# A change to a kernel

A Trainium2 kernel in raw Bass. Each change is traced through the code before it is run; then its result is given, and at the end why.

## The inputs

From the reference program:

~~~python
D_MODEL = 1024
BATCH = 1
SEQ = 256
DEPTH = 2
RET_HEADS = 4
RET_DK = 256
RET_DV = 512
RET_CHUNK = 128
MLA_HEADS = 8
MLA_NOPE = 128
MLA_ROPE = 64
MLA_V = 128
MLA_Q_RANK = 256
MLA_KV_RANK = 256
ATTN_Q_BLOCK = 128
MOBA_HEADS = 16
MOBA_DH = D_MODEL // MOBA_HEADS
MOBA_BLOCK = 256
MOBA_TOPK = 3
MOBA_Q_CHUNK = 32
ROPE_THETA = 10000.0
LN_EPS = 1e-5
RMS_EPS = 1e-6
NEG = -1e30
DN_ALPHA = (2.0 * DEPTH) ** 0.25
DN_BETA = (8.0 * DEPTH) ** -0.25
N_EVEN = (DEPTH + 1) // 2
N_ODD = DEPTH // 2
RET_W = RET_HEADS * RET_DV
MLA_W = MLA_HEADS * MLA_V
MOBA_W = MOBA_HEADS * MOBA_DH
EVEN_SPLITS = (RET_HEADS * RET_DK, RET_HEADS * RET_DK, RET_W, RET_W,
               MLA_Q_RANK, MLA_KV_RANK, MLA_ROPE, MLA_W)
EVEN_IN = sum(EVEN_SPLITS)
ODD_SPLITS = (MOBA_W, MOBA_W, MOBA_W, MOBA_W)
ODD_IN = sum(ODD_SPLITS)
DEPTH_2 = 1
CHUNK = 64
ATT_HEADS = 8
ATT_HEAD_DIM = 64
ATT_WIDTH = ATT_HEADS * ATT_HEAD_DIM
N_PREV_CHUNKS = 8
BAND_CHUNKS = N_PREV_CHUNKS + 1
SSD_CONV = 4
def setup_inputs(seed=0):
    out = dict(first_inputs(seed))
    for name, value in second_inputs(seed + 1).items():
        if name != "x":
            out[name + "_2"] = value
    return out
def setup_inputs(seed=0):
    import zlib
    import numpy as np
    out = dict(_drawn_inputs(seed))
    spreads = {}
    factors = {'q_norm_even': 8.0, 'kv_norm_even': 8.0, 'rel_bias_2': 8.0, 'conv_b_2': 6.454}
    for name, (base, spread) in spreads.items():
        noise = np.random.default_rng([zlib.crc32(name.encode()), seed]).standard_normal(out[name].shape)
        drawn = base * np.exp(spread * noise) if base else spread * noise
        out[name] = __import__('jax').numpy.asarray(drawn.astype(out[name].dtype))
    for name, factor in factors.items():
        out[name] = (out[name] * factor).astype(out[name].dtype)
    return out
~~~

## The kernel

This version passes the check below. Parts that the changes do not touch are left out, as marked.

~~~python
from contextlib import ExitStack
import numpy as np
import concourse.bass as bass
from concourse import mybir
F32 = mybir.dt.float32
F32R = mybir.dt.float32r
I32 = mybir.dt.int32
ALU = mybir.AluOpType
ACT = mybir.ActivationFunctionType
AX = mybir.AxisListType.X
P = 128
S = 256
D = 1024
T = S // P
KD = D // P
NCOL = 512
# ... lines 17 to 21 left out
MLA_HEADS, NOPE, ROPE = 8, 128, 64
MOBA_HEADS, DH = 16, 64
BAND_HEADS = 8
SSD_HEADS, SSD_P, SSD_N, SSD_G = 16, 64, 128, 2
CONV_DIM = 1536
CONV_TILES = CONV_DIM // P
# ... lines 28 to 33 left out
C_ID, C_TRI, C_ONES, C_MASK = 0, 128, 256, 384
C_QN, C_KVN, C_LNG, C_LNB, C_MIX, C_MLP, C_SSDN = 768, 770, 772, 788, 804, 812, 820
C_CONV = 829
C_DT, C_A, C_SKIP = 889, 905, 921
C_END = 937
# ... lines 39 to 45 stand in the diff
REST = 3
# ... lines 47 to 49 left out
def shape_tables():
    i = np.arange(P)
    table = np.zeros((P, C_QN), np.float32)
# ... lines 53 to 68 left out
def angle_table(positions):
    i = np.arange(P)
    table = np.zeros((P, E_END), np.float32)
# ... lines 72 to 75 left out
    table[:, E_FROPE] = np.tile(np.float32(1.0) / np.power(np.float32(10000.0), half), P // (ROPE // 2))
# ... lines 77 to 90 left out
    def __init__(self, chunk, src, nk, k0, cols, order=None, rows=0):
        self.chunk, self.src, self.nk, self.k0, self.cols = chunk, src, nk, k0, cols
# ... lines 93 to 104 left out
class Chunk:
    def __init__(self, number, layout, acts, width, epilogue, **info):
        self.n, self.layout, self.acts, self.width, self.epilogue = number, layout, acts, width, epilogue
# ... lines 108 to 113 stand in the diff
        c = Chunk(len(chunks), layout, acts, width, epilogue, **info)
        chunks.append(c)
        return c
    def rows(ap, k0, nk, c0, cols):
        return ap[k0 * P:(k0 + nk) * P, c0:c0 + cols].rearrange("(k p) n -> p k n", p=P)
    def load(c, ap, k0, nk, c0, cols=NCOL, order=None, acts_k0=None, src=None, width=None):
# ... lines 120 to 128 left out
    def step(*s):
        steps.append(s)
# ... lines 131 to 208 left out
        after = []
# ... lines 210 to 267 left out
    (_, first), (_, second), v_end = steps[at:]
# ... lines 269 to 295 left out
    rows_pieces = {}
# ... lines 297 to 339 left out
    step("mix_rows", rows_pieces["out"])
# ... lines 341 to 347 stand in the diff
    step("mix_end", rows_pieces["dt"].n + 2)
    c_dt = rows_pieces["dt"].chunk
    step("dt_copy", c_dt)
    for n in range(3):
        c = chunk("feat", "x", NCOL, "conv_in", dst=4 * n)
        load(c, w["w_in_2"], 0, 4, SX + n * NCOL)
# ... lines 354 to 359 stand in the diff
        load(c, w["w_in_2"], 4, 4, SX + n * NCOL)
# ... lines 361 to 376 left out
        c.pieces[0].full = True
# ... lines 378 to 394 left out
    def second_out(k0, n, nk=4):
# ... lines 396 to 435 left out
def build(nc, w, out):
    chunks, pieces, steps = plan(w)
# ... lines 438 to 440 left out
        if p and p.chunk.n not in order:
            order[p.chunk.n] = len(order)
    down = [c for c in chunks if c.acts == "ff"]
    turn = 0
    for c in sorted(chunks, key=lambda c: order[c.n]):
        if c in down:
            c.pair, c.turn = 2 + down.index(c), None
        elif c.info.get("aside"):
            c.pair, c.turn = 2, None
        else:
# ... lines 451 to 462 stand in the diff
        def sb(name, shape, dt=F32):
            return ctx.enter_context(nc.sbuf_tensor(name, shape, dt))
        def sem(name):
            return ctx.enter_context(nc.semaphore(name))
        cst = sb("cst", [P, C_END])
# ... lines 468 to 471 left out
        res = sb("res", [P, T, D])
        x_hi = sb("x_hi", [P, KD, S], F32R)
        x_lo = sb("x_lo", [P, KD, S], F32R)
# ... lines 475 to 480 left out
        R3 = sb("R3", [P, 4096])
        tmp = sb("tmp", [P, 2048])
# ... lines 483 to 485 left out
        gated = sb("gated", [P, 2, S])
        half_neg_t = sb("half_neg", [P, 1])
        ssd_c = sb("ssd_c", [P, 10, 2 * SSD_HEADS])
# ... lines 489 to 494 stand in the diff
            pass
        cat2_hi = sb("cat2_hi", [P, 16, S], F32R)
        cat2_lo = sb("cat2_lo", [P, 16, S], F32R)
        zb = sb("zb", [P, 4096])
        acc = ctx.enter_context(nc.psum_tensor("acc", [P, 4, 2, 512], F32))
        aux = acc[:, 2:4].rearrange("p a b n -> p (a b) n")
        ident = cst[:, C_ID:C_ID + P]
        tri = cst[:, C_TRI:C_TRI + P]
        ones = cst[:, C_ONES:C_ONES + P]
        causal = cst[:, C_MASK:C_MASK + 3 * P]
        decay = tmp[:, 0:RET_HEADS * 3 * P].rearrange("p (h n) -> p h n", h=RET_HEADS)
        region = {"R1": R1, "R2": R2, "R3": R3, "zb": zb}
        ln_g_col, ln_b_col = cst[:, C_LNG:C_LNG + 16], cst[:, C_LNB:C_LNB + 16]
# ... lines 508 to 513 stand in the diff
                "cat2": (cat2_hi, cat2_lo), "ff": (cat2_hi, cat2_lo)}
        q_pe = R2[:, 0:1024].rearrange("p (g s) -> p g s", g=4)
        k_pe = R2[:, 1024:1280].rearrange("p (g s) -> p g s", g=1)
        bias = zb[:, 2048:4096].rearrange("p (h n) -> p h n", h=BAND_HEADS)
        conv_in = R2[:, 0:CONV_TILES * (S + 3)].rearrange("p (c s) -> p c s", c=CONV_TILES)
# ... lines 519 to 531 left out
        names = ("tables_landed", "decay_landed", "x_landed", "early_landed", "raw_rest0", "raw_rest1", "warm_ready", "x_lo_last", "gb_landed", "bias_landed",
# ... lines 533 to 539 left out
                 "rows_var", "rows_rstd", "rows_half", "rows_done", "rows_turned", "rows_hi", "rows_lo", "normed_hi", "normed_lo", "pool_own", "dve_own", "act_own", "pe_own",
                 "conv_first", "conv_read", "conv_tanh", "dt_copied", "dt_summed", "dt_exp_in", "dt_exp", "dt_ln_in", "dt_ln", "a_ready", "cum_turned", "cums_ready",
# ... lines 542 to 548 stand in the diff
        block = ctx.enter_context(nc.Block())
# ... lines 550 to 557 left out
            def wait(self):
                self.eng.wait_ge(sems[self.last[0]], self.last[1])
# ... lines 560 to 576 left out
        def weights_of(p):
            def tiles(low, b):
                return [b[:, place(p, k * p.cols, low):place(p, k * p.cols, low) + p.cols] for k in range(p.nk)]
            return [tiles(low, b) for low, b in enumerate(room_of(p))]
# ... lines 581 to 649 left out
        def hi_prep(eng, own, n):
            hi_first(eng, own, n)
            hi_rest(eng, own, n)
# ... lines 653 to 683 left out
        MLA_COPIES = 4 + 1 + 1 + 1 + 4 + 2
        MOBA_COPIES = MLA_COPIES + 6
        late = set()
        for s0, s1, s2 in zip(steps, steps[1:], steps[2:]):
            if s0[0] == "piece" and s1[0] == "mlp_split":
# ... lines 689 to 695 stand in the diff
        TURNS = {("ssd", 0): 0, "mlp": 4}
        Z_READS = max(c.read_count for c in chunks if c.epilogue == "silu_tok")
# ... lines 698 to 719 left out
        by = lambda e, f=None: [c.read_count for c in chunks if c.epilogue == e and (f is None or f(c))]
        GATE_READS = by("silu_feat", lambda c: True)
# ... lines 722 to 728 stand in the diff
                r, width, c0 = i
                if r == "R1" and width == 2048:
                    return R1[:, :].rearrange("p (t n) -> p t n", t=T)[:, :, c0:c0 + NCOL]
                if width == 2048:
                    return region[r][:, :].rearrange("p (t n) -> p t n", t=T)[:, :, c0:c0 + NCOL]
                base = (c0 // 2048) * 2048 if width == 1024 else 2048
                v = region[r][:, base:base + T * width].rearrange("p (t n) -> p t n", t=T)
                return v[:, :, c0 - base:c0 - base + c.width]
            r, c0 = i
            return region[r][:, c0:c0 + 1024].rearrange("p (b n) -> p b n", b=2)
        @block.sync
        def _(sp):
# ... lines 741 to 744 left out
            def swap(c):
                pr, m = rot_products(rot_n[c.n]), 1 if c.width == P else 4
                sp.wait_ge(*due("acc_read_act", c.read_count))
                for q in range(4):
                    sp.dma_start(pr[32 * (q ^ 1):32 * (q ^ 1) + 32, 1, 0:m, :], pr[32 * q:32 * q + 32, 0, 0:m, :]).then_inc(rot_swapped[rot_n[c.n] % 2], 16)
            for p in loading:
# ... lines 751 to 758 left out
                elif n == 3:
                    sp.dma_start(cst[:, :], w["tables"]).then_inc(sems["tables_landed"], 16)
                elif n == 6:
                    sp.dma_start(res[:, :, :], w["x"].rearrange("(t p) n -> p t n", p=P)).then_inc(sems["x_landed"], 16)
# ... lines 763 to 771 left out
                for i, src in enumerate(p.srcs):
                    dst = raw[:, p.slot, i * per:(i + 1) * per]
                    if len(src.shape) == 3:
                        dst = dst.rearrange("p (a b) -> p a b", a=src.shape[1])
                    if n < 2 and i:
                        if n == 0:
                            load_x_T(1)
                        sp.dma_start(dst, src).then_inc(sems[f"raw_rest{n}"], 16)
                        continue
                    sp.dma_start(dst, src).then_inc(raw_landed[p.slot], 16)
            for t in range(T):
                for h in range(2):
# ... lines 784 to 787 left out
                    sp.dma_start(out[t * P:(t + 1) * P, h * NCOL:(h + 1) * NCOL], tmp[:, o:o + NCOL]).then_inc(sems["out_landed"], 16)
            sp.wait_ge(*due("out_landed", 64))
        @block.tensor
        def _(pe):
# ... lines 792 to 823 left out
            def keep_busy(bank, count):
                for _ in range(count):
                    ins = pe.matmul(bank[:, 0:S], ident, cst[:, 0:S], start=True, stop=True)
                own(ins)
# ... lines 828 to 861 left out
            def products_of(p, ks):
                c = p.chunk
                hi, lo = acts[c.acts]
# ... lines 865 to 873 left out
                wh, wl = weights_of(p)
# ... lines 875 to 881 left out
                for k in ks:
# ... lines 883 to 889 left out
                    if c.layout == "tok":
                        for t in range(T):
                            o = acc[:, c.pair, t, 0:p.cols]
                            xh, xl = hi[:, ka, t * P:(t + 1) * P], lo[:, ka, t * P:(t + 1) * P]
# ... lines 894 to 911 left out
            def products_of_tokens(p, t, k0=0, k1=4):
                c = p.chunk
                hi, lo = acts[c.acts]
                wh, wl = weights_of(p)
                o = acc[:, c.pair, t, 0:p.cols]
                for k in range(k0, k1):
# ... lines 918 to 921 left out
                    xh, xl = hi[:, ka, t * P:(t + 1) * P], lo[:, ka, t * P:(t + 1) * P]
# ... lines 923 to 931 left out
            def last_columns(p, h):
                c = p.chunk
                hi, lo = acts[c.acts]
                wh, wl = weights_of(p)
                cs = slice(h * S, (h + 1) * S)
                o = acc[:, down[0].pair, h, 0:S]
                for k in range(p.nk):
                    ka = p.k0 % 16 + k
                    xh, xl = hi[:, ka, P:2 * P], lo[:, ka, P:2 * P]
                    pe.matmul(o, xh, wh[k][:, cs], start=k == 0, stop=False)
                    pe.matmul(o, xh, wl[k][:, cs], start=False, stop=False)
                    ins = pe.matmul(o, xl, wh[k][:, cs], start=False, stop=k == p.nk - 1)
                own(ins, "piece_used" if h else "tokens_used")
# ... lines 945 to 958 stand in the diff
                            for j in range(4):
                                k = 4 * h + j
                                ins = pe.matmul(acc[32 * j:32 * j + 32, c.pair, 0, ts], w_hi[:, p.home, place(p, 0, 0) + 32 * k:place(p, 0, 0) + 32 * k + 32].bitcast(F32), x[:, k, ts].bitcast(F32),
                                                start=(h == 0 and x is hi), stop=(h > 0 and x is lo), skip_group_check=True)
                else:
# ... lines 964 to 972 stand in the diff
                        ins = pe.matmul(o, lo[:, p.k0 + k, ts], wh[k], start=False, stop=stop)
                if t:
# ... lines 975 to 992 stand in the diff
                c = p.chunk
                if t == 0 and p is c.pieces[0]:
                    before = by_turn[c.turn - 2]
                    pe.wait_ge(*due("acc_read_" + before.reader, before.read_count))
# ... lines 997 to 1007 left out
            def mlp_turn(half):
# ... lines 1009 to 1011 left out
                pe.wait_ge(*due("acc_read_dve", SSD_READS[half]))
# ... lines 1013 to 1040 left out
            for s in steps:
# ... lines 1042 to 1052 left out
                elif kind == "turn_rows":
# ... lines 1054 to 1063 stand in the diff
                        pe.wait_ge(*due("rot_ready", 4))
# ... lines 1065 to 1076 left out
                elif kind == "ret_values":
                    h = i
                    pe.wait_ge(*due("ret_decayed", h + 1))
                    pe.wait_ge(*due("acc_read_act", 4))
# ... lines 1081 to 1104 left out
                elif kind == "scores":
# ... lines 1106 to 1108 left out
                    if a == 0:
                        pe.wait_ge(*due("ret_lo", 8))
                        pe.wait_ge(*due("acc_read_act", MLA_COPIES - 4))
                        pe.wait_ge(*due("rope_ready", 2))
                    if a == 4:
                        pe.wait_ge(*due("acc_read_act", MLA_COPIES - 2))
                    if a == 8:
                        pe.wait_ge(*due("rope_ready", 4))
# ... lines 1117 to 1123 stand in the diff
                    blocks = ((0, 0, P), (P, P, S))
# ... lines 1125 to 1157 left out
                elif kind == "values" and i < 8:
# ... lines 1159 to 1162 left out
                    else:
                        pe.wait_ge(*due("acc_read_act", MLA_COPIES))
# ... lines 1165 to 1170 left out
                elif kind == "values" and i % 2:
                    a = i - 1
                    u = UNIT[a]
# ... lines 1174 to 1180 stand in the diff
                        v, h0 = R3[:, 2048:3072].rearrange("p (t n) -> p t n", t=T), a - 24
# ... lines 1182 to 1257 left out
        def _(act):
            own = Own(act, "act_own")
            def turned_hi(t0, gain, hi, signal):
                for b in range(4):
                    act.wait_ge(*due("normed_turned", t0 + b + 1))
                    for f in range(2):
                        k = 2 * b + f
# ... lines 1265 to 1291 stand in the diff
                if kind == "piece":
# ... lines 1293 to 1310 left out
                elif kind == "wide_first":
# ... lines 1312 to 1314 left out
                    own(act.activation(hi, r, ACT.Copy), "wide_first")
                elif kind == "wide_hi":
# ... lines 1317 to 1334 stand in the diff
                    for b in range(2 * i, 2 * i + 2):
# ... lines 1336 to 1354 left out
                    own(act.activation(trig[:, i, :, :], trig[:, i, :, :], ACT.Sin), "trig_ready")
# ... lines 1356 to 1365 stand in the diff
                    elif c.epilogue == "rotate" and rot_n[c.n] >= 4:
                        n = rot_n[c.n]
                        act.wait_ge(*due("piece_used", c.pieces[-1].n + 1))
# ... lines 1369 to 1377 left out
                    elif c.epilogue == "keep_ranks":
                        act.wait_ge(*due("piece_used", c.pieces[-1].n + 1))
# ... lines 1380 to 1392 stand in the diff
                        if m == 2:
# ... lines 1394 to 1399 left out
                    elif c.epilogue == "relu2":
                        n = c.info["dst"]
                        act.wait_ge(*due("piece_used", c.pieces[-1].n + 1))
                        if n:
                            act.wait_ge(*due("acc_read_dve", c.read_count - 1))
                        own(act.activation(tmp[:, 0:1024].rearrange("p (b n) -> p b n", b=2), a2, ACT.Relu), "relu_ready")
                        act.wait_ge(*due("acc_read_dve", c.read_count))
                        if n >= 4:
                            act.wait_ge(*due("piece_used", ff2_used[n - 4]))
# ... lines 1409 to 1441 left out
                elif kind == "gate":
# ... lines 1443 to 1445 left out
                    if u == 8:
                        act.wait_ge(*due("acc_read_dve", Y_READS[0]))
                    if u == 16:
                        act.wait_ge(*due("acc_read_dve", Y_READS[1]))
                    own(act.activation(acts[b][0][:, tile, :], gated[:, u % 2, :], ACT.Copy), "cat_hi_ready")
                elif kind == "final":
                    act.wait_ge(*due("acc_read_dve", FINAL_READS))
# ... lines 1453 to 1498 left out
        def _(dve):
# ... lines 1500 to 1509 left out
            def low_prep(n):
                low_first(n)
                low_rest(n)
# ... lines 1513 to 1563 left out
                own(dve.scalar_tensor_tensor(v, v, DN_ALPHA, acc[:, last_two[m].chunk.pair, t, :], ALU.mult, ALU.add), "acc_read_dve" if t else None)
# ... lines 1565 to 1570 left out
            def first_norm(t):
                dve.wait_ge(*due("gb_landed", 32))
                for h in range(2):
                    o, hs = t * D + h * NCOL, slice(h * NCOL, (h + 1) * NCOL)
# ... lines 1575 to 1582 left out
                own(dve.scalar_tensor_tensor(v, v, DN_ALPHA, acc[:, last_out[m].chunk.pair, t, :], ALU.mult, ALU.add), "acc_read_dve" if t else None)
# ... lines 1584 to 1591 left out
                own(dve.tensor_scalar(stats[:, 36 + t:37 + t], mv[:, 1:2], LN_EPS, None, ALU.add), "mix_var")
# ... lines 1593 to 1597 left out
            def row_normed(t):
                dve.wait_ge(*due("mix_rstd", t + 1))
                for h in range(2):
                    o = t * D + h * NCOL
                    own(dve.scalar_tensor_tensor(res[:, t, h * NCOL:(h + 1) * NCOL], tmp[:, o:o + NCOL], stats[:, 44 + t:45 + t],
                                                 R2[:, D + h * NCOL:D + (h + 1) * NCOL], ALU.mult, ALU.add), "mix_row")
            def row_mean_square(t):
# ... lines 1605 to 1615 stand in the diff
                dve.wait_ge(*due("rows_hi", 2 * t + h + 1))
                o = x_lo[:, 4 * h:4 * h + 4, t * P:(t + 1) * P]
                own(dve.tensor_tensor(o, aux[:, 2 * t + h, :].rearrange("p (k s) -> p k s", k=4),
                                      x_hi[:, 4 * h:4 * h + 4, t * P:(t + 1) * P].bitcast(F32), ALU.subtract), "rows_lo")
            def turned_lo(gain, hi, lo, hi_name, hi_base, signal):
                for b in range(4):
                    dve.wait_ge(*due(hi_name, hi_base + b + 1))
                    for f in range(2):
                        k = 2 * b + f
                        ins = dve.scalar_tensor_tensor(lo[:, k, :], aux[:, b, f * S:(f + 1) * S], gain[:, k:k + 1],
                                                       hi[:, k, :].bitcast(F32), ALU.mult, ALU.subtract)
                    own(ins, signal)
# ... lines 1628 to 1633 stand in the diff
                dve.wait_ge(*due("cb_read", 1))
                own(dve.tensor_tensor(seg[:, i % 2], seg[:, i % 2], cb[:, b, g:g + 1, :].to_broadcast([P, 8, P]), ALU.mult), "m_ready")
            def finish(i):
                b, g = i // 2, i % 2
                dve.wait_ge(*due("y_near", i + 1))
# ... lines 1639 to 1645 stand in the diff
            held_low = None
            for at, s in enumerate(steps):
# ... lines 1648 to 1671 left out
                elif kind == "epi":
                    c = i
                    a2 = acc[:, c.pair, :, :]
                    if c.epilogue == "rotate":
                        n = rot_n[c.n]
                        if n < 4:
                            dve.wait_ge(*due("piece_used", c.pieces[-1].n + 1))
                            dve.wait_ge(*due("trig_ready", c.info["table"] + 1))
# ... lines 1680 to 1690 left out
                    elif c.epilogue.startswith("silu"):
                        dve.wait_ge(*due("piece_used", c.pieces[-1].n + 1))
                        dve.wait_ge(*due("tanh_ready", tanh_n[c.n]))
                        o = epi_dst(c)
                        own(dve.scalar_tensor_tensor(o, o, 1.0, a2, ALU.add, ALU.mult), "acc_read_dve")
                    elif c.pieces[-1].by_tokens:
                        dve.wait_ge(*due("piece_used", c.pieces[-2].n + 1))
# ... lines 1698 to 1707 left out
                        dve.wait_ge(*due("piece_used", len(pieces)))
# ... lines 1709 to 1711 left out
                        own(dve.tensor_tensor_reduce(probs.rearrange("p a n -> p (a n)")[:, D:D + S], v, v, 1.0 / D, stats[:, 42:43], ALU.mult, ALU.add, stats[:, 37:38]),
# ... lines 1713 to 1718 stand in the diff
                        if c.acts == "ff":
                            for t in range(T):
                                own(dve.scalar_tensor_tensor(r[:, t], a2[:, t], mlp_scale[:, t:t + 1], r[:, t], ALU.mult, ALU.add), "acc_read_dve" if t else None)
                        else:
# ... lines 1723 to 1731 stand in the diff
                        n = c.info["dst"]
                        dve.wait_ge(*due("piece_used", c.pieces[-1].n + 1))
# ... lines 1734 to 1761 left out
                elif kind == "rank_spread":
                    dve.wait_ge(*due("ranks_spread", 1))
                    dve.wait_ge(*due("acc_read_act", 5))
# ... lines 1765 to 1829 left out
                elif kind == "gate":
# ... lines 1831 to 1836 left out
                    if u < 16:
                        g = R1[:, u * S:(u + 1) * S] if u < 8 else R1[:, 2048 + (u - 8) * S:2048 + (u - 7) * S]
                        if u == 0 or u == 8:
                            dve.wait_ge(*due("acc_read_dve", GATE_READS[u // 8]))
                        if u == 8 + 4:
                            dve.wait_ge(*due("acc_read_dve", GATE_READS[2]))
# ... lines 1843 to 1852 left out
                elif kind == "first_rows":
# ... lines 1854 to 1863 left out
                    dve.wait_ge(*due("piece_used", last_two[0].n + 1))
# ... lines 1865 to 1868 left out
                    dve.wait_ge(*due("piece_used", last_two[1].n + 1))
# ... lines 1870 to 1878 left out
                elif kind == "wide_first":
                    dve.wait_ge(*due("scores_ready", MLA_HEADS + MOBA_HEADS))
                    dve.wait_ge(*due("wide_first", 1))
# ... lines 1882 to 1888 left out
                elif kind == "mix_rows":
                    last_out = i
                    dve.wait_ge(*due("rows_done", 2))
                    dve.wait_ge(*due("mix_used", 1))
                    row_add(0, 0)
                    row_part(0, 0)
                    dve.wait_ge(*due("mix_used", 2))
# ... lines 1896 to 1898 left out
                    row_centred(0)
# ... lines 1900 to 1918 stand in the diff
                    own(dve.tensor_scalar(conv_c[:, :, :], conv_c[:, :, :], 0.5, None, ALU.mult), "pad_ready")
                    dve.wait_ge(*due("bias_landed", 16 * BAND_HEADS))
# ... lines 1921 to 1926 stand in the diff
                    else:
# ... lines 1928 to 1963 left out
                elif kind == "dt_copy":
                    dve.wait_ge(*due("piece_used", i.pieces[-1].n + 1))
# ... lines 1966 to 2058 left out
        def _(pool):
# ... lines 2060 to 2067 left out
            def low_prep(n):
                low_first(n)
                low_rest(n)
# ... lines 2071 to 2080 left out
            pool.dma_start(tmp[:, 0:RET_HEADS * 3 * P], w["decay"]).then_inc(sems["decay_landed"], 16)
            def gains(l):
                pool.dma_start(R2[:, 0:1024], w["ln_g"][l:l + 1].to_broadcast([P, D])).then_inc(sems["gb_landed"], 16)
                pool.dma_start(R2[:, 1024:2048], w["ln_b"][l:l + 1].to_broadcast([P, D])).then_inc(sems["gb_landed"], 16)
            for s in steps:
# ... lines 2086 to 2093 left out
                elif kind == "epi" and i.epilogue == "rotate":
# ... lines 2095 to 2097 left out
                    if n < 4:
                        pool.wait_ge(*due("acc_read_dve", c.read_count))
# ... lines 2100 to 2103 left out
                    pool.wait_ge(*due("acc_read_act", c.read_count))
# ... lines 2105 to 2131 left out
                elif kind == "mix_rows":
# ... lines 2133 to 2138 stand in the diff
                    if i:
                        pool.wait_ge(*due("normed_turned", 8))
                        pool.dma_start(R2[:, 0:1024], w["norm_final_w_2"].to_broadcast([P, D])).then_inc(sems["gb_landed"], 16)
# ... lines 2142 to 2147 left out
                elif kind == "low" and i == 8:
                    pool.wait_ge(*due("acc_read_dve", Y_READS[0]))
                    table = w["rel_bias_2"]
# ... lines 2151 to 2156 left out
                elif kind == "final":
# ... lines 2158 to 2160 left out
                    pool.wait_ge(*due("acc_read_dve", FINAL_READS))
# ... lines 2162 to 2198 left out
~~~

## The check

Each version is built for the chip and then run in the instruction-level simulator with its race detector on. The run must end, and the outputs must be finite and agree with the reference within bounds. A version can fail by a data race, a semaphore race, a deadlock, NaN or inf, wrong values, a read of memory that it has not written, or a refusal by the build. The simulator fills memory that was never written with NaN and refuses most reads of bytes that still belong to an earlier tile.

## Change 1, to the kernel above

~~~diff
--- before.py
+++ after.py
@@ -39,7 +39,7 @@
 E_FRET, E_FROPE, E_SIGN, E_END = 256, 257, 258, 259
 RAW_SLOTS = 3
 WARM = 9
-BUSY_MIX = (5, 1)
+BUSY_MIX = 4
 LAG = 3
 HALF = 1024
 SLACK = 128
@@ -108,6 +108,7 @@
         self.info = info
         self.pieces = []
         self.banks = None
+        self.scaled = False
 def plan(w):
     chunks, pieces, steps = [], [], []
     def chunk(layout, acts, width, epilogue, **info):
@@ -341,7 +342,6 @@
     step("mix_turn", 0)
     step("rows_of", (rows_pieces["v"], 0, 0, 8))
     step("mix_turn", 1)
-    step("rows_of", (rows_pieces["dt"], 0, 0, 8))
     step("rows_of", (rows_pieces["v"], 1, 0, 8))
     step("epi", rows_pieces["v"].chunk)
     step("rows_of", (rows_pieces["dt"], 1, 0, 8))
@@ -354,6 +354,7 @@
         if n:
             step("conv", 2 * (n - 1))
         else:
+            step("mix_spread", 0)
             step("dt_sum", c_dt)
             step("epi", c_dt)
             step("softplus", 0)
@@ -451,12 +452,15 @@
             c.pair, c.turn = turn % 2, turn
             turn += 1
     by_turn = {c.turn: c for c in chunks if c.turn is not None}
-    READER = {"keep_ranks": "act", "copy_tok": "act", "copy_feat": "act", "conv_in": "act", "copy_dt": "dve"}
+    after_mix = min(c.n for c in chunks if c.epilogue == "copy_dt") - 1
+    for c in chunks:
+        c.scaled = c.acts == "x" and c.n >= after_mix and c.epilogue != "relu2"
+    READER = {"keep_ranks": "act", "copy_tok": "act", "copy_feat": "act", "conv_in": "dve", "copy_dt": "dve"}
     reads = {"act": 0, "dve": 0}
     for s in steps:
         if s[0] == "epi":
             c = s[1]
-            c.reader = "act" if c.info.get("table") == 1 else READER.get(c.epilogue, "dve")
+            c.reader = "act" if c.info.get("table") == 1 else "dve" if c.scaled and c.layout == "feat" else READER.get(c.epilogue, "dve")
             reads[c.reader] += 1
             c.read_count = reads[c.reader]
     with ExitStack() as ctx:
@@ -489,6 +493,7 @@
         dt_sel = sb("dt_sel", [P, SSD_HEADS])
         conv_c = cst[:, C_CONV:C_CONV + 60].rearrange("p (a k) -> p a k", a=5)
         stats = sb("stats", [P, 64])
+        r_row = sb("r_row", [P, S])[:, :]
         soft = sb("soft", [P, PROBS, 2, 2])
         sb("cat_gap", [P, 208])
         with nc.sbuf_tensor("cat_hi", [P, 24, S], F32R) as cat_hi, nc.sbuf_tensor("cat_lo", [P, 24, S], F32R) as cat_lo:
@@ -508,6 +513,8 @@
         mix_col, mlp_col = cst[:, C_MIX:C_MIX + 8], cst[:, C_MLP:C_MLP + 8]
         ssdn_col = cst[:, C_SSDN:C_SSDN + 8]
         half_neg = half_neg_t[:, 0:1]
+        mix_r = stats[:, 46:48]
+        half_r = stats[:, 56:58]
         x_T = R1[:, 2048:4096].rearrange("p (k s) -> p k s", k=KD)
         early = probs.rearrange("p a n -> p (a n)")[:, 2 * 3 * P:]
         acts = {"x": (x_hi, x_lo), "ranks": (cat_hi[:, 20:24], cat_lo[:, 20:24]), "cat": (cat_hi, cat_lo),
@@ -542,7 +549,7 @@
                  "seg_rows", "seg_exp", "m_ready", "silu_ready", "far_ready", "far_read", "cb_ready", "cb_read", "xs_turned", "xs_read", "y_near",
                  "y_far_ready", "y_read", "edge_ready", "edge_exp", "y_gated", "y_sq", "y_rstd", "relu_ready", "ff_hi", "ff_lo",
                  "tokens_used", "tokens_summed", "last_squared", "gain_ready", "first_scaled", "half_ready", "cols_set", "pad_ready", "final_ready",
-                 "wide_first", "mix_used", "mix_var", "mix_rstd", "mix_row", "mix_squared", "mix_mean", "mix_r", "mix_scaled", "mix_turned", "mix_hi", "mix_lo")
+                 "wide_first", "mix_used", "mix_var", "mix_rstd", "mix_row", "mix_squared", "mix_mean", "mix_r", "mix_diag", "mix_spread", "mix_half", "row_scale", "mix_turned", "mix_hi", "mix_lo")
         sems = {n: sem(n) for n in names}
         def due(name, value):
             return sems[name], value
@@ -689,7 +696,7 @@
                 late |= {s0[1].n - 1, s0[1].n}
         late |= {p.n for p in pieces if p.chunk.acts == "cat" and p.k0 == 20}
         mix_at = [s[0] for s in steps].index("mix_rows")
-        v_piece, dt_piece, *_ = [s[1][0] for s in steps[mix_at:] if s[0] == "rows_of"]
+        v_piece, *_, dt_piece = [s[1][0] for s in steps[mix_at:] if s[0] == "rows_of"]
         conv_piece = pieces[dt_piece.n + 1]
         waiting = {at for at, (s0, s1) in enumerate(zip(steps, steps[1:])) if s0[0] in ("piece", "rest") and s1[0] in ("scores", "ssd_cb")}
         held = {s0[1].n for s0, s1 in zip(steps, steps[1:]) if s0[0] == "piece" and s1[0] == "mlp_split"}
@@ -722,7 +729,7 @@
         GATE_READS = [GATE_READS[1], GATE_READS[2], GATE_READS[3]]
         SSD_READS = by("add", lambda c: c.acts == "cat2")
         FINAL_READS = min(by("add", lambda c: c.acts == "ff"))
-        CONV_READS = by("conv_in")
+        QK_READS = max(by("copy_feat", lambda c: c.scaled))
         def epi_dst(c):
             i = c.info["dst"]
             if c.layout == "tok":
@@ -945,14 +952,17 @@
             def rows_of(p, t, k0, k1):
                 c = p.chunk
                 hi, lo = acts[c.acts]
-                if p is c.pieces[0] and t == 0:
+                if p is c.pieces[0] and (t == 0 or p is dt_piece):
                     before = by_turn[c.turn - 2]
                     pe.wait_ge(*due("acc_read_" + before.reader, before.read_count))
                 if c.acts == "cat2":
                     heads_ready(c, p.k0 + k0, p.k0 + k1)
                 pe.wait_ge(*due("hi_ready", p.n + 1))
                 pe.wait_ge(*due("lo_ready", n_dve[p.n]))
-                ts = slice(t * P, (t + 1) * P)
+                ts = slice(0, S) if p is dt_piece else slice(t * P, (t + 1) * P)
+                if p is v_piece:
+                    v_rows(p, t)
+                    return
                 if p.order == "beside":
                     for h in range(2):
                         for x in (hi, lo):
@@ -964,9 +974,6 @@
                     wh, wl = weights_of(p)
                     o = acc[:, c.pair, t, 0:p.cols]
                     for k in range(k0, k1):
-                        if c.acts == "x" and k % 2 == 0:
-                            pe.wait_ge(*due("mix_hi", 4 * t + k // 2 + 1))
-                            pe.wait_ge(*due("mix_lo", 4 * t + k // 2 + 1))
                         start, stop = p is c.pieces[0] and k == 0, p is c.pieces[-1] and k == p.nk - 1
                         pe.matmul(o, hi[:, p.k0 + k, ts], wh[k], start=start, stop=False)
                         pe.matmul(o, hi[:, p.k0 + k, ts], wl[k], start=False, stop=False)
@@ -975,18 +982,39 @@
                     own(ins, "piece_used")
                 elif k1 == p.nk and p is c.pieces[-1] and c.acts == "cat2":
                     own(ins, "mix_used")
+            def v_rows(p, t):
+                hi, lo = acts[p.chunk.acts]
+                wh, wl = weights_of(p)
+                def high(u, b):
+                    pe.wait_ge(*due("mix_hi", 4 * u + b + 1))
+                    for k in (2 * b, 2 * b + 1):
+                        xh, o = hi[:, k, u * P:(u + 1) * P], acc[:, p.chunk.pair, u, 0:p.cols]
+                        pe.matmul(o, xh, wh[k], start=k == 0, stop=False)
+                        pe.matmul(o, xh, wl[k], start=False, stop=False)
+                def low(u, b):
+                    pe.wait_ge(*due("mix_lo", 4 * u + b + 1))
+                    for k in (2 * b, 2 * b + 1):
+                        xl, o = lo[:, k, u * P:(u + 1) * P], acc[:, p.chunk.pair, u, 0:p.cols]
+                        ins = pe.matmul(o, xl, wh[k], start=False, stop=k == p.nk - 1)
+                    return ins
+                if t == 0:
+                    for b in range(4):
+                        high(0, b)
+                    return
+                for b in range(4):
+                    low(0, b)
+                    high(1, b)
+                for b in range(4):
+                    ins = low(1, b)
+                own(ins, "piece_used")
             def mix_turn(t):
                 if t:
-                    pe.wait_ge(*due("mix_lo", 4))
-                    keep_busy(acc[:, v_piece.chunk.pair, 1, :], BUSY_MIX[1])
-                rows = tmp[:, t * D:(t + 1) * D]
+                    keep_busy(acc[:, v_piece.chunk.pair, 1, :], BUSY_MIX)
                 for h in range(2):
-                    pe.wait_ge(*due("mix_scaled", 2 * t + h + 1))
+                    pe.wait_ge(*due("mix_row", 2 * t + h + 1))
                     for k in range(4 * h, 4 * h + 4):
-                        ins = pe.transpose(aux[:, k // 2, (k % 2) * P:(k % 2 + 1) * P], rows[:, k * P:(k + 1) * P], ident)
-                        if k % 2:
-                            own(ins, "mix_turned")
-                pe.wait_ge(*due("acc_read_dve", by_turn[v_piece.chunk.turn - 2].read_count))
+                        ins = pe.transpose(aux[:, 2 * t + h, (k % 4) * P:(k % 4 + 1) * P], res[:, t, k * P:(k + 1) * P], ident)
+                    own(ins, "mix_turned")
                 if t:
                     state["x"] += 1
             def part(p, t, k0, k1):
@@ -1054,10 +1082,11 @@
                     turn_rows(*i)
                 elif kind == "rows_of":
                     rows_of(*i)
-                elif kind == "mix_rows":
-                    keep_busy(aux[:, 3, :], BUSY_MIX[0])
                 elif kind == "mix_turn":
                     mix_turn(i)
+                elif kind == "mix_spread":
+                    pe.wait_ge(*due("mix_diag", 1))
+                    own(pe.matmul(aux[:, 3, 0:S], ones, gated[:, 1, :], start=True, stop=True), "mix_spread")
                 elif kind == "ret_scores":
                     h = i
                     if h == 0:
@@ -1117,7 +1146,7 @@
                     if a == 16:
                         pe.wait_ge(*due("rope_ready", 6))
                     if a == 24:
-                        pe.wait_ge(*due("acc_read_act", MOBA_COPIES + 1 + 3 + 2))
+                        pe.wait_ge(*due("acc_read_dve", QK_READS))
                         pe.wait_ge(*due("normed_lo", 4))
                     if a:
                         pe.wait_ge(*due("negmax_ready", a))
@@ -1174,7 +1203,7 @@
                     pe.wait_ge(*due("turned_copied", a + 2))
                     pe.wait_ge(*due("out_read", u))
                     if a % 8 == 0:
-                        pe.wait_ge(*due("acc_read_act", MLA_COPIES + 3 * (a // 8) if a < 24 else MOBA_COPIES + 1 + 3 + 2 + 1))
+                        pe.wait_ge(*due("acc_read_act", MLA_COPIES + 3 * (a // 8) if a < 24 else MOBA_COPIES + 1 + 1))
                     if a < 24:
                         v, h0 = R1[:, 0:2048].rearrange("p (t n) -> p t n", t=T), a - 8
                     else:
@@ -1265,27 +1294,21 @@
                         ins = act.activation(hi[:, k, :], aux[:, b, f * S:(f + 1) * S], ACT.Copy, scale=gain[:, k:k + 1])
                     own(ins, signal)
             scratch = probs.rearrange("p a n -> p (a n)")[:, 0:D]
-            def row_squares(t):
-                for h in range(2):
-                    act.wait_ge(*due("mix_row", 2 * t + h + 1))
-                    if t and h == 0:
-                        act.wait_ge(*due("mix_squared", 2))
-                    hs = slice(h * NCOL, (h + 1) * NCOL)
-                    own(act.activation(scratch[:, hs], res[:, t, hs], ACT.Square, scale=D ** -0.5, accum_out=stats[:, 38 + 2 * t + h:39 + 2 * t + h]),
-                        "mix_squared")
+            def row_squares(t, h):
+                act.wait_ge(*due("mix_row", 2 * t + h + 1))
+                if t and h == 0:
+                    act.wait_ge(*due("mix_squared", 2))
+                hs = slice(h * NCOL, (h + 1) * NCOL)
+                own(act.activation(scratch[:, hs], res[:, t, hs], ACT.Square, scale=D ** -0.5, accum_out=stats[:, 38 + 2 * t + h:39 + 2 * t + h]),
+                    "mix_squared")
             def last_squares(t, c0, c1, at):
                 own(act.activation(scratch[:, 0:c1 - c0], res[:, t, c0:c1], ACT.Square, scale=D ** -0.5, accum_out=stats[:, at:at + 1]), "last_squared")
                 own.wait()
-            def row_scaled(t):
-                act.wait_ge(*due("mix_r", t + 1))
-                for h in range(2):
-                    hs = slice(h * NCOL, (h + 1) * NCOL)
-                    own(act.activation(tmp[:, t * D + h * NCOL:t * D + (h + 1) * NCOL], res[:, t, hs], ACT.Copy, scale=stats[:, 46 + t:47 + t]), "mix_scaled")
             def row_hi(t):
                 for b in range(4):
-                    act.wait_ge(*due("mix_turned", 4 * t + b + 1))
+                    act.wait_ge(*due("mix_turned", 2 * t + b // 2 + 1))
                     for k in range(2 * b, 2 * b + 2):
-                        ins = act.activation(x_hi[:, k, t * P:(t + 1) * P], aux[:, b, (k % 2) * P:(k % 2 + 1) * P], ACT.Copy, scale=mix_col[:, k:k + 1])
+                        ins = act.activation(x_hi[:, k, t * P:(t + 1) * P], aux[:, 2 * t + k // 4, (k % 4) * P:(k % 4 + 1) * P], ACT.Copy, scale=mix_col[:, k:k + 1])
                     own(ins, "mix_hi")
             for s in steps:
                 kind, i = s
@@ -1317,18 +1340,21 @@
                     (r, hi, _), = split_views(i, 4, 8)
                     own(act.activation(hi, r, ACT.Copy), "hi_ready")
                 elif kind == "mix_rows":
-                    row_squares(0)
-                    hi_prep(act, own, dt_piece.n)
-                    row_scaled(0)
+                    row_squares(0, 0)
                 elif kind == "mix_turn":
                     row_hi(i)
                     if i == 0:
+                        row_squares(0, 1)
+                        hi_prep(act, own, dt_piece.n)
                         hi_first(act, own, conv_piece.n)
-                        row_squares(1)
-                        row_scaled(1)
                     else:
+                        row_squares(1, 0)
+                        row_squares(1, 1)
                         hi_rest(act, own, conv_piece.n)
                         hi_first(act, own, conv_piece.n + 1)
+                elif kind == "mix_spread":
+                    act.wait_ge(*due("mix_spread", 1))
+                    own(act.activation(r_row, aux[:, 3, 0:S], ACT.Copy), "row_scale")
                 elif kind == "mix_end":
                     hi_rest(act, own, i)
                 elif kind == "mlp_split":
@@ -1356,10 +1382,21 @@
                 elif kind == "epi":
                     c = i
                     a2 = acc[:, c.pair, :, 0:c.width] if c.layout == "tok" else acc[:, c.pair, :, :]
-                    if c.epilogue in ("copy_tok", "copy_feat"):
+                    if c.scaled and c.epilogue == "copy_tok":
                         act.wait_ge(*due("piece_used", c.pieces[-1].n + 1))
-                        scale = DH ** -0.5 if c.acts == "x" and c.info["dst"] == ("R3", 0) else 1.0
-                        own(act.activation(epi_dst(c), a2, ACT.Copy, scale=scale), "acc_read_act")
+                        act.wait_ge(*due("mix_r", T))
+                        for t in range(T):
+                            ins = act.activation(epi_dst(c)[:, t], a2[:, t], ACT.Copy, scale=mix_r[:, t:t + 1])
+                        own(ins, "acc_read_act")
+                    elif c.scaled and c.epilogue == "silu_tok":
+                        act.wait_ge(*due("piece_used", c.pieces[-1].n + 1))
+                        act.wait_ge(*due("mix_half", 1))
+                        for t in range(T):
+                            ins = act.activation(epi_dst(c)[:, t], a2[:, t], ACT.Tanh, scale=half_r[:, t:t + 1])
+                        own(ins, "tanh_ready")
+                    elif c.epilogue in ("copy_tok", "copy_feat") and not c.scaled:
+                        act.wait_ge(*due("piece_used", c.pieces[-1].n + 1))
+                        own(act.activation(epi_dst(c), a2, ACT.Copy), "acc_read_act")
                     elif c.epilogue.startswith("silu"):
                         act.wait_ge(*due("piece_used", c.pieces[-1].n + 1))
                         own(act.activation(epi_dst(c), a2, ACT.Tanh, scale=0.5), "tanh_ready")
@@ -1380,13 +1417,8 @@
                         own(act.activation(R3[:, 0:1024].rearrange("p (b n) -> p b n", b=2), a2, ACT.Square), "squares_ready")
                         own(act.activation(R3[:, 2048:3072].rearrange("p (b n) -> p b n", b=2), a2, ACT.Copy), "acc_read_act")
                     elif c.epilogue == "conv_in":
-                        act.wait_ge(*due("piece_used", c.pieces[-1].n + 1))
                         act.wait_ge(*due("pad_ready", 1))
-                        for b in range(2):
-                            f = c.info["dst"] + 2 * b
-                            ins = act.activation(conv_in[:, f:f + 2, 3:], a2[:, b, :].rearrange("p (f s) -> p f s", f=2), ACT.Copy)
-                        own(ins, "acc_read_act")
-                        own.wait()
+                        act.wait_ge(*due("acc_read_dve", c.read_count))
                         m = c.info["dst"] // 4
                         if m < 2:
                             act.wait_ge(*due("mix_lo", 8))
@@ -1605,11 +1637,11 @@
                 dve.wait_ge(*due("mix_squared", 2 * t + 2))
                 own(dve.scalar_tensor_tensor(stats[:, 42 + t:43 + t], stats[:, 38 + 2 * t:39 + 2 * t], LN_EPS, stats[:, 39 + 2 * t:40 + 2 * t], ALU.add, ALU.add),
                     "mix_mean")
-            def row_lo(t, b0, b1):
-                for b in range(b0, b1):
-                    dve.wait_ge(*due("mix_hi", 4 * t + b + 1))
+            def row_lo(t):
+                for b in range(4):
+                    dve.wait_ge(*due("mix_hi", 4 * t + 2 * (b // 2) + 2))
                     for k in range(2 * b, 2 * b + 2):
-                        ins = dve.scalar_tensor_tensor(x_lo[:, k, t * P:(t + 1) * P], aux[:, b, (k % 2) * P:(k % 2 + 1) * P], mix_col[:, k:k + 1],
+                        ins = dve.scalar_tensor_tensor(x_lo[:, k, t * P:(t + 1) * P], aux[:, 2 * t + k // 4, (k % 4) * P:(k % 4 + 1) * P], mix_col[:, k:k + 1],
                                                        x_hi[:, k, t * P:(t + 1) * P].bitcast(F32), ALU.mult, ALU.subtract)
                     own(ins, "mix_lo")
             def rows_lo(t, h):
@@ -1628,6 +1660,8 @@
             def last_add(t, c0, c1, bank, signal=None):
                 v = res[:, t, c0:c1]
                 own(dve.scalar_tensor_tensor(v, bank, mlp_scale[:, t:t + 1], v, ALU.mult, ALU.add), signal)
+            def rows_scale(n):
+                return r_row.rearrange("p (a s) -> p a s", a=1).to_broadcast([P, n, S])
             def masked(i):
                 b, g = i // 2, i % 2
                 dve.wait_ge(*due("seg_exp", i + 1))
@@ -1639,7 +1673,7 @@
                 y = y_ssd[:, b, 8 * g:8 * g + 8, :].rearrange("p h n -> p (h n)")
                 own(dve.tensor_tensor(y, y, aux[:, 2 + g, :], ALU.add), "y_read")
                 own.wait()
-                own(dve.tensor_tensor(y, y, zb[:, i * 512:(i + 1) * 512], ALU.mult))
+                own(dve.scalar_tensor_tensor(y, y, mix_r[:, b:b + 1], zb[:, i * 512:(i + 1) * 512], ALU.mult, ALU.mult))
                 own.wait()
                 own(dve.bn_stats(stats[:, 8 + 6 * i:14 + 6 * i], y))
             own(dve.memset(gated[:, :, :], 0.0), "warm_ready")
@@ -1713,6 +1747,21 @@
                             "var_ready")
                     elif c.epilogue == "residual":
                         continue
+                    elif c.epilogue == "conv_in":
+                        dve.wait_ge(*due("piece_used", c.pieces[-1].n + 1))
+                        dve.wait_ge(*due("row_scale", 1))
+                        for b in range(2):
+                            f = c.info["dst"] + 2 * b
+                            ins = dve.tensor_tensor(conv_in[:, f:f + 2, 3:], a2[:, b, :].rearrange("p (f s) -> p f s", f=2), rows_scale(2), ALU.mult)
+                            if b == 0:
+                                own(ins)
+                        own(ins, "acc_read_dve")
+                    elif c.scaled and c.epilogue == "copy_feat":
+                        dve.wait_ge(*due("piece_used", c.pieces[-1].n + 1))
+                        scale = DH ** -0.5 if c.info["dst"] == ("R3", 0) else 1.0
+                        dst = R3[:, c.info["dst"][1]:c.info["dst"][1] + 1024]
+                        own(dve.scalar_tensor_tensor(dst.rearrange("p (f s) -> p f s", f=4), a2.rearrange("p b (f s) -> p (b f) s", f=2), scale, rows_scale(4),
+                                                     ALU.mult, ALU.mult), "acc_read_dve")
                     elif c.epilogue in ("residual", "add"):
                         dve.wait_ge(*due("piece_used", c.pieces[-1].n + 1))
                         r = res[:, :, c.info["n"] * NCOL:(c.info["n"] + 1) * NCOL]
@@ -1723,9 +1772,12 @@
                             own(dve.scalar_tensor_tensor(r, r, 1.0, a2, ALU.mult, ALU.add), "acc_read_dve")
                     elif c.epilogue == "copy_dt":
                         dve.wait_ge(*due("dt_summed", 1))
-                        v = ssd_c[:, 0, :].rearrange("p (t n) -> p t n", t=T)
-                        own(dve.tensor_tensor(v, a2[:, 1, 0:32].rearrange("p (t n) -> p t n", t=T), cst[:, C_DT:C_DT + 16].rearrange("p (a n) -> p a n", a=1).to_broadcast([P, T, 16]),
-                                          ALU.add), "acc_read_dve")
+                        for t in range(T):
+                            hs = slice(t * SSD_HEADS, (t + 1) * SSD_HEADS)
+                            ins = dve.scalar_tensor_tensor(ssd_c[:, 0, hs], a2[:, 1, hs], mix_r[:, t:t + 1], cst[:, C_DT:C_DT + 16], ALU.mult, ALU.add)
+                            if t == 0:
+                                own(ins)
+                        own(ins, "acc_read_dve")
                         dve.wait_ge(*due("acc_read_dve", c.read_count))
                         own(dve.scalar_tensor_tensor(ssd_c[:, 3, :], ssd_c[:, 0, :], -1.0, ssd_c[:, 0, :], ALU.mult, ALU.min), "dt_exp_in")
                     elif c.epilogue == "relu2":
@@ -1900,19 +1952,18 @@
                     row_normed(0)
                     dve.wait_ge(*due("piece_used", last_out[0].n + 1))
                     row_add(0, 1)
-                    row_mean_square(0)
                     row_part(0, 1)
                     dve.wait_ge(*due("piece_used", last_out[1].n + 1))
                     row_add(1, 1)
                     row_part(1, 1)
                     row_moments(1)
                     row_centred(1)
-                    row_lo(0, 0, 2)
                     row_normed(1)
-                    row_lo(0, 2, 4)
+                    row_lo(0)
+                    row_mean_square(0)
+                    row_lo(1)
+                    low_prep(dt_piece.n)
                     row_mean_square(1)
-                    low_prep(dt_piece.n)
-                    row_lo(1, 0, 4)
                     low_prep(conv_piece.n)
                     own(dve.memset(conv_in[:, :, 0:3], 0.0))
                     own(dve.tensor_reduce(dt_sel[:, :], ident.rearrange("p (g h) -> p h g", h=SSD_HEADS), AX, ALU.add))
@@ -1921,6 +1972,12 @@
                     own(dve.memset(bias[0:64, :, 0:64], NEG), "half_ready")
                 elif kind == "mix_end":
                     low_prep(i)
+                elif kind == "mix_spread":
+                    dve.wait_ge(*due("mix_r", T))
+                    for t in range(T):
+                        ins = dve.tensor_scalar(gated[:, 1, t * P:(t + 1) * P], ident, mix_r[:, t:t + 1], None, ALU.mult)
+                    own(ins, "mix_diag")
+                    own(dve.tensor_scalar(half_r, mix_r, 0.5, None, ALU.mult), "mix_half")
                 elif kind == "mlp_split":
                     if i == 0:
                         low_prep(last_piece + 1)
@@ -2133,6 +2190,7 @@
                     for t in range(T):
                         pool.wait_ge(*due("mix_var", t + 1))
                         inverse_root(stats[:, 44 + t:45 + t], stats[:, 36 + t:37 + t], "mix_rstd")
+                    for t in range(T):
                         pool.wait_ge(*due("mix_mean", t + 1))
                         inverse_root(stats[:, 46 + t:47 + t], stats[:, 42 + t:43 + t], "mix_r")
                 elif kind == "mlp_split":
~~~

### Trace

1. Hunks in order.
   - `BUSY_MIX` becomes 4 and `scaled` is added to chunks.
   - `rows_of(dt, 0)` is dropped and the step `mix_spread` is added.
   - Readers: `conv_in` and scaled feat chunks move from ACT to DVE.
   - New `r_row` (1 KiB per partition), `mix_r` = stats 46:48, `half_r` = stats 56:58.
   - Semaphores: `mix_scaled` goes; `mix_diag`, `mix_spread`, `mix_half`, `row_scale` come.
   - `dt_piece` is the last `rows_of`; `CONV_READS` becomes `QK_READS`.
   - PE: `v_rows`, `mix_turn` transposing `res` into aux bank `2t+h`, a ones matmul into aux bank 3, two new count waits.
   - ACT: squares per half, `row_scaled` gone, scaled copies and tanh.
   - DVE: `row_lo` per bank, new epilogues, `finish` with `mix_r`, reordered mix. Pool: two loops.

2. Is the algebra whole? Previously x was multiplied by r before the transpose; now `x_hi`/`x_lo` hold gain times the normed row, and r must reach every product of it. v gets `scale=mix_r[:, t:t + 1]`. dt gets `a2 * mix_r + bias`. conv and q/k get `r_row`, with q keeping `DH ** -0.5`. For z, tanh gets `half_r`, the silu leaves z(1+tanh), and `finish` computes `y * mix_r * zb`. In `finish`, `b` = i//2 is the token block, so column b is right; zb offset i·512 = b·1024 + g·512 agrees with `epi_dst` at width 1024. relu2 is excluded, its input being normed separately.

3. Does r spread correctly? DVE writes `ident * mix_r[:, t]` at columns t·128, a diagonal per block. The `ones` product sums partitions, so every row of `aux[:, 3, 0:256]` holds r[s]. ACT copies it to `r_row` and raises `row_scale`; `conv_in` waits for it, and q/k follow on the same DVE stream. `gated` was last read while the out projection's inputs were being made, and `mix_row` lies behind that projection.

4. mix_turn and banks. t=0 writes banks 0, 1 and t=1 writes 2, 3, four 128-column fp32 transposes each (512 columns, one bank). `mix_turned` rises once per bank: 1, 2, 3, 4. ACT waits `2t + b//2 + 1`: 1,1,2,2 then 3,3,4,4. DVE waits `mix_hi` at `4t + 2*(b//2) + 2`: 2,2,4,4 then 6,6,8,8. So ACT has finished both halves of a bank before DVE opens it. The Trainium skill's PSUM page says two engines on one bank and quadrant at once is an error even for two reads; this wait keeps them apart. The old `mix_lo` 4 wait protected reused banks, which are no longer reused.

5. Removed waits in `mix_turn`. The `acc_read_dve` wait went with the transposes; does `keep_busy` now hit a live bank? It writes the v pair's bank 1 at t=1, after `rows_of(v, 0)`, whose `t == 0` branch waits for the chunk two turns earlier. That chunk's count rises with `row_add(1, ·)`, covering both token banks. dt runs only at t=1, and `(t == 0 or p is dt_piece)` retains its wait.

6. v_rows by hand. t=0: eight high pairs on bank 0, waiting `mix_hi` 1..4, start at k=0. t=1: low(0, b) waits `mix_lo` 1..4, high(1, b) waits `mix_hi` 5..8, then low(1, b) waits `mix_lo` 5..8. The two groups live in different banks, so a start in bank 1 leaves bank 0's bits alone. `keep_busy` data there is overwritten by k=0. `piece_used` rises once.

7. dt. `ts` is 0:256; four 32-partition outputs in one bank, started at h=0 with hi, each in its own quadrant. It reads all of x; PE has already waited for `mix_hi` 8 and `mix_lo` 8 in `v_rows`. `if t:` still raises `piece_used`. The list after `mix_at` is v, v, dt, so the star unpacking gives dt, provided no later `rows_of` lies in omitted lines.

8. Can the mix deadlock?
   - DVE: `row_normed(1)` needs `mix_rstd` 2. Pool's first loop gives it without waiting for `mix_mean`, which DVE makes later; the split loop is needed for that.
   - `row_mean_square(0)` needs `mix_squared` 2, from ACT after `row_hi(0)`.
   - `row_lo(1)` needs `row_hi(1)`, which needs `mix_turn(1)` on PE. PE gets there after `v_rows` t=0, needing only `mix_hi` 4.
   - `low_prep(dt)` needs ACT's `hi_prep(dt)`, issued before `row_hi(1)`.
   - `row_mean_square(1)` needs `mix_squared` 4, issued by ACT before the v copy that waits for `mix_r`.
   No cycle appears.

9. ACT scratch. `row_squares(1, 0)` waits for `mix_squared` 2, both t=0 halves; `row_squares(1, 1)` follows it. Counts 1..4 match `mix_mean`'s 2t+2.

10. Bank 3 reuse: `mix_spread` overwrites what `row_lo(1)` read. PE waits `mix_diag`, raised on DVE after `row_lo(1)`, itself after ACT's `mix_hi` 8. The next writers of bank 3 are in omitted lines; those using conv output stand behind `row_scale` through DVE.

11. Changed counts. Old waits were `MOBA_COPIES + 1 + 3 + 2` and `+ 1` more. Three conv and two q/k reads leave ACT, so the values wait becomes +1+1, exactly five fewer, and scores take `QK_READS` on DVE. `by_turn` readers derive from the same `c.reader`: conv 0 waits on v (ACT), conv 1 on dt (DVE). In `conv_in`, ACT waits `acc_read_dve` at `c.read_count` before touching the tile, replacing `own.wait()`. Whether an omitted line still uses `CONV_READS` or an old ACT count is not visible.

12. Operands and space. The DVE forms have one PSUM input and SBUF others; `(b f) s` over two 512-word banks has a regular stride of 256. `r_row` adds 1 KiB; the full sum cannot be formed. Stats 46:48 now live at least until `finish`, and 56:58 are new; printed users (8..31, 36..47) do not overlap, bar the mix's own slots.

13. Weighing: no printed line yields a fault. The riskiest new access is the shared-bank reading by `row_hi` and `row_lo`, closed by `4 * t + 2 * (b // 2) + 2`. Remaining risk lies in omitted users of `stats`, bank 3 and ACT counts; should one exist, a race or deadlock would be first. A pass is expected.

Verdict before the run: it passes the check (chance of passing: 75 in 100).

### Result

The version passed the check. It also gave the right result on a Trainium2 chip.

## Why change 1 passed

A near version failed with a data race:

~~~text
PsumBankConflict: PSUM bank conflict (core 0): Activation READ(acc) and the earlier PE WRITE(acc) both use PSUM bank 4, partitions 0-31, and nothing orders them: the earlier instruction is PE instruction #2562 and engine Activation is only synchronized with PE instructions through #2560.
Prior Instruction I-3841 :  PE Matmult out=[dt.float32@acc_set+2432:[[4096, 128], [1, 128]]] in=[dt.float32@cst_set:[[937, 128], [1, 128]], dt.float32@res_set+384:[[2048, 128], [1, 128]]] start_tensor_calc=True stop_tensor_calc=True is_transpose=True tile_size=(128, 128) tile_position=(0, 0)  update:S[mix_turned]++1
[cut]
~~~

From that version to this one:

~~~diff
--- before.py
+++ after.py
@@ -697,5 +697,5 @@
         late |= {p.n for p in pieces if p.chunk.acts == "cat" and p.k0 == 20}
         mix_at = [s[0] for s in steps].index("mix_rows")
-        v_piece, dt_piece, *_ = [s[1][0] for s in steps[mix_at:] if s[0] == "rows_of"]
+        v_piece, *_, dt_piece = [s[1][0] for s in steps[mix_at:] if s[0] == "rows_of"]
         conv_piece = pieces[dt_piece.n + 1]
         waiting = {at for at, (s0, s1) in enumerate(zip(steps, steps[1:])) if s0[0] in ("piece", "rest") and s1[0] in ("scores", "ssd_cb")}
@@ -1015,6 +1015,5 @@
                     for k in range(4 * h, 4 * h + 4):
                         ins = pe.transpose(aux[:, 2 * t + h, (k % 4) * P:(k % 4 + 1) * P], res[:, t, k * P:(k + 1) * P], ident)
-                        if k % 2:
-                            own(ins, "mix_turned")
+                    own(ins, "mix_turned")
                 if t:
                     state["x"] += 1
@@ -1308,5 +1307,5 @@
             def row_hi(t):
                 for b in range(4):
-                    act.wait_ge(*due("mix_turned", 4 * t + b + 1))
+                    act.wait_ge(*due("mix_turned", 2 * t + b // 2 + 1))
                     for k in range(2 * b, 2 * b + 2):
                         ins = act.activation(x_hi[:, k, t * P:(t + 1) * P], aux[:, 2 * t + k // 4, (k % 4) * P:(k % 4 + 1) * P], ACT.Copy, scale=mix_col[:, k:k + 1])
@@ -1641,5 +1640,5 @@
             def row_lo(t):
                 for b in range(4):
-                    dve.wait_ge(*due("mix_hi", 4 * t + b + 1))
+                    dve.wait_ge(*due("mix_hi", 4 * t + 2 * (b // 2) + 2))
                     for k in range(2 * b, 2 * b + 2):
                         ins = dve.scalar_tensor_tensor(x_lo[:, k, t * P:(t + 1) * P], aux[:, 2 * t + k // 4, (k % 4) * P:(k % 4 + 1) * P], mix_col[:, k:k + 1],
@@ -2192,4 +2191,5 @@
                         pool.wait_ge(*due("mix_var", t + 1))
                         inverse_root(stats[:, 44 + t:45 + t], stats[:, 36 + t:37 + t], "mix_rstd")
+                    for t in range(T):
                         pool.wait_ge(*due("mix_mean", t + 1))
                         inverse_root(stats[:, 46 + t:47 + t], stats[:, 42 + t:43 + t], "mix_r")
~~~

The weak place is a bank shared by four transposes. `mix_turn` writes `aux[:, 2 * t + h, ...]` for k = 4h..4h+3, and the skill's PSUM page says two engines in one bank and quadrant at once is an error, whatever the columns.

Now `own(ins, "mix_turned")` stands after the k loop, one count per bank, and `row_hi` waits `2 * t + b // 2 + 1`, so ACT opens a bank only after its fourth transpose.

The near version raised `mix_turned` at every odd k, and `row_hi(0)` at b = 0 waited for 1, which k = 1 supplies. The message agrees. Output offset 2432 is 2048 + 384, bank 4, which is `aux` bank 0, and `res` offset 384 is k = 3, t = 0. That is PE #2562, while ACT was synchronized only through #2560, which fits k = 1.

`row_lo` had the same flaw one engine on: its old `4 * t + b + 1` let DVE read a bank while ACT read the other half. `4 * t + 2 * (b // 2) + 2` closes that. The near run stopped at the PE–ACT pair, so the DVE case was not run.

The trace in hindsight. The forecast was right. Step 4 decided it: "rises once per bank", with counts 1,1,2,2 and 3,3,4,4 for ACT, and 2,2,4,4 and 6,6,8,8 for DVE, all recounted true.

Step 5, "That chunk's count rises with `row_add(1, ·)`", is false if, as is likely, the two out chunks hold the turns just before v. The first argument picks `last_out[m]` and only t = 1 signals, so v's wait is met by `row_add(0, 1)`.

Step 8, "needing only `mix_hi` 4", is false: `rows_of` first waits on `acc_read_`, `hi_ready` and `lo_ready`. No cycle results.

Steps 3, 7, 10, 11 and 12 rested partly on left-out lines; the result settles those doubts for this build.

To carry over. When a change packs more writes into one PSUM bank, recount every signal and wait per bank rather than per column range, for the writer against the first reader and for the two readers against each other.
